# A change to a kernel

A Trainium2 kernel in raw Bass. Each change is traced through the code before it is run; then its result is given, and at the end why.

## The inputs

From the reference program:

~~~python
D_MODEL = 1024
BATCH = 1
SEQ = 512
DEPTH = 1
DEC_BATCH = 1
DEC_SEQ = 32
PAST_LEN = 1024
CHUNK = 64
D_MIX = D_MODEL
D_MLSTM = D_MIX // 2
D_RET = D_MIX - D_MLSTM
H_M = 4
H_R = 4
DH_M = D_MLSTM // H_M
DH_R = D_RET // H_R
D_FF = ((8 * D_MODEL // 3 + 255) // 256) * 256
D_IN = 4 * D_MLSTM + 4 * D_RET + 2 * H_M
ROPE_BASE = 10000.0
EPS = 1e-6
GN_EPS = 1e-5
LOG_GAMMA = np.log(1.0 - 2.0 ** (-5.0 - np.arange(H_R))).astype(np.float32)
kernel_name = "hymba_mlstm_retention_macaron_stream_step"
_drawn_inputs = setup_inputs
def setup_inputs(seed: int = 0) -> dict:
    key = jax.random.key(seed)
    ks = jax.random.split(key, 24)
    nrm = jax.random.normal
    gain = lambda k, d: 1.0 + 0.02 * nrm(k, (DEPTH, d), jnp.float32)
    b_gates = jnp.concatenate([
        0.1 * nrm(ks[10], (DEPTH, H_M), jnp.float32),
        jnp.linspace(3.0, 6.0, H_M, dtype=jnp.float32)[None, :] + 0.1 * nrm(ks[11], (DEPTH, H_M), jnp.float32)], axis=-1)
    return {
        "x_prompt": nrm(ks[0], (BATCH, SEQ, D_MODEL), jnp.float32),
        "x_sample": nrm(ks[1], (DEC_BATCH, DEC_SEQ, D_MODEL), jnp.float32),
        "state_mlstm_C": 0.1 * nrm(ks[2], (DEPTH, DEC_BATCH, H_M, DH_M, DH_M), jnp.float32),
        "state_mlstm_n": 0.1 * nrm(ks[3], (DEPTH, DEC_BATCH, H_M, DH_M), jnp.float32),
        "state_mlstm_m": 0.5 * nrm(ks[4], (DEPTH, DEC_BATCH, H_M), jnp.float32),
        "state_ret_R": 0.1 * nrm(ks[5], (DEPTH, DEC_BATCH, H_R, DH_R, DH_R), jnp.float32),
        "g_ffn1": gain(ks[6], D_MODEL),
        "w_ffn1_gate": nrm(ks[7], (DEPTH, D_MODEL, D_FF), jnp.float32) * D_MODEL ** -0.5,
        "w_ffn1_up": nrm(ks[8], (DEPTH, D_MODEL, D_FF), jnp.float32) * D_MODEL ** -0.5,
        "w_ffn1_down": nrm(ks[9], (DEPTH, D_FF, D_MODEL), jnp.float32) * D_FF ** -0.5,
        "g_mix": gain(ks[12], D_MODEL),
        "w_in": nrm(ks[13], (DEPTH, D_MODEL, D_IN), jnp.float32) * D_MODEL ** -0.5,
        "b_gates": b_gates,
        "g_gn_mlstm": gain(ks[14], D_MLSTM),
        "g_gn_ret": gain(ks[15], D_RET),
        "w_out": nrm(ks[16], (DEPTH, D_MIX, D_MODEL), jnp.float32) * D_MIX ** -0.5,
        "g_ffn2": gain(ks[17], D_MODEL),
        "w_ffn2_gate": nrm(ks[18], (DEPTH, D_MODEL, D_FF), jnp.float32) * D_MODEL ** -0.5,
        "w_ffn2_up": nrm(ks[19], (DEPTH, D_MODEL, D_FF), jnp.float32) * D_MODEL ** -0.5,
        "w_ffn2_down": nrm(ks[20], (DEPTH, D_FF, D_MODEL), jnp.float32) * D_FF ** -0.5,
        "g_final": 1.0 + 0.02 * nrm(ks[21], (D_MODEL,), jnp.float32),
    }
def setup_inputs(seed=0):
    import zlib
    import numpy as np
    out = dict(_drawn_inputs(seed))
    spreads = {}
    factors = {'g_ffn1': 3.336, 'g_gn_mlstm': 8.0, 'g_gn_ret': 7.545, 'g_ffn2': 8.0, 'g_final': 2.743}
    for name, (base, spread) in spreads.items():
        noise = np.random.default_rng([zlib.crc32(name.encode()), seed]).standard_normal(out[name].shape)
        drawn = base * np.exp(spread * noise) if base else spread * noise
        out[name] = __import__('jax').numpy.asarray(drawn.astype(out[name].dtype))
    for name, factor in factors.items():
        out[name] = (out[name] * factor).astype(out[name].dtype)
    return out
~~~

## The kernel

This version passes the check below. Parts that the changes do not touch are left out, as marked.

~~~python
from contextlib import ExitStack
import numpy as np
import concourse.bass as bass
from concourse import mybir
ALU = mybir.AluOpType
ACT = mybir.ActivationFunctionType
F32 = mybir.dt.float32
F32R = mybir.dt.float32r
P = 128
H = 4
EPS = 1e-6
GN_EPS = 1e-5
# ... lines 13 to 15 left out
def shape_tables(tp, ts):
# ... lines 17 to 32 left out
    assert table.shape == (P, 2 * t + 8 * P + 8)
    return table
def hybrid_trunk_step(nc, x_prompt, x_sample, state_mlstm_C, state_mlstm_n, state_mlstm_m, state_ret_R,
# ... lines 36 to 39 left out
    TP, D = x_prompt.shape[1], x_prompt.shape[2]
    TS = x_sample.shape[1]
    T = TP + TS
    TH = T // 2
    DT = D // P
    F = w_ffn1_gate.shape[2]
    FT = F // P
    NC = TP // P
    CH = [slice(c * P, (c + 1) * P) for c in range(NC)] + [slice(TP, T)]
    V1 = P + 1
    assert D == 8 * P and T % 2 == 0 and TH <= 512 and TP == 512 and TS == 32
    STD = 4
    PAIRS = (range(0, 8), range(8, 18))
    FC, F0 = (12, FT - 12), (0, 12)
    DOWN_K = [[(0, 6), (6, 12)], [(0, 5), (5, FT - 12)]]
    UNITS_F, TILES_F = 2 * STD + 4 * DT, 2 * STD + 2 * DT
    U_F1 = 0
    U_GATE = U_F1 + UNITS_F
    U_IN = U_GATE + 1
    U_OUT = U_IN + 8 * H
    U_F2 = U_OUT + DT
    U_END = U_F2 + UNITS_F
# ... lines 62 to 67 stand in the diff
    LAST_CHUNKS = [(2, 3, NC), (0, 1)]
    LAST_COLS = [slice(2 * P, T), slice(0, 2 * P)]
    DVE_COLS, ACT_COLS = slice(0, 5 * P), slice(5 * P, D)
    RAW = 4
    T_F1 = 0
    T_GATE = T_F1 + TILES_F
    T_IN = T_GATE + 1
    T_OUT = T_IN + 8 * H
    T_F2 = T_OUT + DT
    T_STD = (T_F1, T_F2)
    T_DOWN = [[t + 2 * STD + DT * c for c in range(2)] for t in T_STD]
    def down_unit(s):
        for n in range(2):
            for c in range(2):
                if U_DOWN[n][c] <= s < U_DOWN[n][c] + 2 * DT:
                    return n, c, s - U_DOWN[n][c]
        return None
    def k_tiles(s):
        unit = down_unit(s)
# ... lines 87 to 103 left out
    with ExitStack() as ctx:
        at = {"next": -(-nc.sbuf_base // 32) * 32}
        def sb(name, shape, dt=F32):
            handle = nc.alloc_sbuf_tensor_at(name, shape, dt, offset=at["next"])
            at["next"] += -(-int(np.prod(shape[1:])) * 4 // 32) * 32
            return handle
        def sem(name):
            return ctx.enter_context(nc.semaphore(name))
        xT = sb("xT", [P, DT, T])
# ... lines 113 to 118 left out
        sq_sum, ident = sum_ident[:, 0:T], sum_ident[:, T:T + P]
        ones = sb("ones", [P, P])
        gains = sb("gains", [P, 5 * DT])
        eps = sb("eps", [P, 1])
        unused = sb("unused", [P, 1])
        w_gates = sb("w_gates", [P, DT, 2 * H])
        row_small = sb("row_small", [H, 16])
        G_FFN1, G_MIX, G_FFN2, G_FINAL, G_GN = (DT * n for n in range(5))
        xg_region = at["next"]
        xg_hi = sb("xg_hi", [P, DT, T], F32R)
        xg_lo = sb("xg_lo", [P, DT, T], F32R)
        xg_end = at["next"]
        at["next"] = xg_region
        y_tok = sb("y_tok", [P, NC + 1, D])
        x_gain = sb("x_gain", [P, 2, T])
        rms_tok = sb("rms_tok", [P, 2, NC + 1])
        rms_bias = sb("rms_bias", [P, NC + 1])
        assert at["next"] <= xg_end
        at["next"] = stage_region = xg_end
        x_tok = sb("x_tok", [P, NC + 1, D])
        gain_rows = sb("gain_rows", [5 * DT, P])
        x_squared = sb("x_squared", [P, D])
# ... lines 141 to 146 stand in the diff
        h_lo = sb("h_lo", [P, FC[0], T], F32R)
        gate_n = sq
        h_f = sb("h_f", [P, T])
        x_op_hi = sb("x_op_hi", [P, 3, KH, TH], F32R)
        x_op_lo = sb("x_op_lo", [P, 3, KH, TH], F32R)
        w_src = sb("w_src", [P, BLOCKS - 1, KH, P])
        kept_region = at["next"]
        kept = sb("kept", [P, 2, 4, TH])
        pair_gate = sq, rstd
        pair_h = h_f, sq_sum
        ffn_end = at["next"]
        at["next"] = kept_region + 4 * TH * 4
        gate_s = sb("gate_s", [P, T])
        gate_r = sb("gate_r", [P, T])
        assert at["next"] <= ffn_end
        at["next"] = xg_region
        x_late_hi = sb("x_late_hi", [P, 4, KH, TH], F32R)
        x_late_lo = sb("x_late_lo", [P, 4, KH, TH], F32R)
        assert at["next"] <= xg_end
        at["next"] = h_region + STD * T * 4
        x_hat = sb("x_hat", [P, DT, T])
        assert at["next"] <= h_region + FC[0] * T * 4
        at["next"] = h_region + (FC[0] + STD) * T * 4
        x_sum = sb("x_sum", [P, 4, KH, TH])
        assert at["next"] <= h_region + 2 * FC[0] * T * 4
# ... lines 172 to 182 left out
        assert at["next"] <= y_ret_end
# ... lines 184 to 210 left out
        assert at["next"] <= after_y_f
# ... lines 212 to 221 left out
        assert at["next"] <= nc.sbuf_usable_end, (at["next"], nc.sbuf_usable_end, ffn_end, mixer_end)
# ... lines 223 to 229 left out
        dense = [ctx.enter_context(nc.psum_tensor(f"dense{n}", [P, 2, 512], F32)) for n in range(2)]
        X = ctx.enter_context(nc.psum_tensor("core_banks", [P, 4, 512], F32))
# ... lines 232 to 274 left out
            return ap.rearrange("p (a b) -> p a b", a=2)
        x_loaded = [sem(f"x_loaded{c}") for c in range(NC + 1)]
        x_end_loaded = sem("x_end_loaded")
        gains_loaded = sem("gains_loaded")
        half_loaded = [sem(f"half_loaded{n}") for n in range(2)]
        half_hi = [sem(f"half_hi{n}") for n in range(2)]
        half_lo = [sem(f"half_lo{n}") for n in range(2)]
        consts_ready = sem("consts_ready")
        gains_ready = sem("gains_ready")
        gains_moved = sem("gains_moved")
        w_loaded = [sem(f"w_loaded{n}") for n in range(RAW)]
        gates_loaded = sem("gates_loaded")
        gate_slots_zeroed = sem("gate_slots_zeroed")
        w_hi_ready = sem("w_hi_ready")
        w_lo_ready = sem("w_lo_ready")
        unit_done = sem("unit_done")
        x_moved = sem("x_moved")
        x_taken = sem("x_taken")
        x_taken_act = sem("x_taken_act")
# ... lines 294 to 299 stand in the diff
        xg_hi_ready = sem("xg_hi_ready")
        xg_lo_ready = sem("xg_lo_ready")
        norm_sums = sem("norm_sums")
        norm_root = sem("norm_root")
        rstd_ready = sem("rstd_ready")
        silu_ready = sem("silu_ready")
        silu_scaled = sem("silu_scaled")
        h_hi_ready = sem("h_hi_ready")
        h_lo_ready = sem("h_lo_ready")
        table_loaded = sem("table_loaded")
        mixer_consts = sem("mixer_consts")
        state_loaded = sem("state_loaded")
        bm_hi_ready = sem("bm_hi_ready")
        bm_split_ready = sem("bm_split_ready")
        gates_biased = sem("gates_biased")
        gates_ln = sem("gates_ln")
        gate_rows_ready = sem("gate_rows_ready")
        gate_cols_moved = sem("gate_cols_moved")
        gate_cols_ready = sem("gate_cols_ready")
# ... lines 319 to 372 left out
        act_step = sem("act_step")
        dve_step = sem("dve_step")
        pool_step = sem("pool_step")
        def chained(eng, s):
            count = [0]
            def link(ins):
                count[0] += 1
                ins.then_inc(s, 1)
                eng.wait_ge(s, count[0])
            return link
        def w_rows(w):
            return w[0].rearrange("(k p) n -> p k n", p=P)
        block = ctx.enter_context(nc.Block())
        @block.sync
        def _(sp):
            def load_x(c):
                if c == NC - 1:
                    sp.dma_start(x_tok[:, c, 0:D // 2], x_prompt[0, CH[c], 0:D // 2]).then_inc(x_loaded[c], 16)
                    sp.dma_start(x_tok[:, c, D // 2:D], x_prompt[0, CH[c], D // 2:D]).then_inc(x_end_loaded, 16)
# ... lines 392 to 398 stand in the diff
            load_x(2)
            sp.dma_start(w_raw[:, 0, 0:DT // 2, :], w_rows(w_ffn1_gate)[:, 0:DT // 2, 0:P]).then_inc(half_loaded[0], 16)
            load_x(3)
            sp.dma_start(w_raw[:, 1, 0:DT // 2, :], w_rows(w_ffn1_up)[:, 0:DT // 2, 0:P]).then_inc(half_loaded[1], 16)
            sp.dma_start(w_raw[:, 0, DT // 2:DT, :], w_rows(w_ffn1_gate)[:, DT // 2:DT, 0:P]).then_inc(w_loaded[0], 16)
            sp.dma_start(w_raw[:, 1, DT // 2:DT, :], w_rows(w_ffn1_up)[:, DT // 2:DT, 0:P]).then_inc(w_loaded[1], 16)
            sp.dma_start(row_small[:, 0:1], b_gates[0, 0:H].rearrange("(h a) -> h a", a=1)).then_inc(gates_loaded, 16)
            sp.dma_start(row_small[:, 1:2], b_gates[0, H:2 * H].rearrange("(h a) -> h a", a=1)).then_inc(gates_loaded, 16)
            sp.dma_start(row_small[:, 2:3], state_mlstm_m[0, 0].rearrange("(h a) -> h a", a=1)).then_inc(gates_loaded, 16)
            def load(i, s, step, source, nk):
                if s >= RAW:
                    sp.wait_ge(w_lo_ready, s - RAW + 1 + step * i)
                sp.dma_start(w_raw[:, s % RAW, 0:nk, :], source).then_inc(w_loaded[s % RAW], 16)
            def load_pair(n, p, w):
                e, P_ = p % 2, pair_index(n, p)
                a = pair_tile(p) * P
                quarter = lambda k, m: w[:, KH * k:KH * (k + 1), a + m * P:a + (m + 1) * P]
                blocks = ((0, quarter(0, 0)), (1, quarter(0, 1)), (3, quarter(1, 0)), (4, quarter(0, 1)), (5, quarter(1, 1)))
                for o, view in blocks:
                    if p - 2 in PAIRS[p >= PAIRS[1][0]]:
                        sp.wait_ge(block_lo, BLOCKS * (P_ - 2) + o + 1)
                    elif e == 0:
                        if p == 0:
                            sp.wait_ge(unit_done, U_STD[n] + 1)
                        else:
                            sp.wait_ge(block_lo, BLOCKS * (P_ - 2) + o + 1)
                    else:
                        sp.wait_ge(w_lo_ready, units_before(n, 0 if p == 1 else 1))
                    sp.dma_start(source(e, o), view).then_inc(block_loaded[e][o], 16)
            def load_down(n, c, u, w):
# ... lines 429 to 431 left out
                if u < RAW:
                    P_ = pair_index(n, PAIRS[c][-1])
                    sp.wait_ge(block_lo, BLOCKS * P_ + (2, BLOCKS, 6, 6)[s % RAW])
                load(0, s, 0, w[:, F0[c] + a:F0[c] + b, j * P:(j + 1) * P], b - a)
            def ffn(n, w_gate, w_up, w_down):
                gate_v, up_v, down_v = w_rows(w_gate), w_rows(w_up), w_rows(w_down)
                for u in range(0 if n else 2, 2 * STD):
                    load(0, U_STD[n] + u, 0, (gate_v, up_v)[u % 2][:, :, (u // 2) * P:(u // 2 + 1) * P], DT)
                    if n == 0 and u == 3:
                        sp.dma_start(w_gates[:, :, :], w_rows(w_in)[:, :, 8 * H * P:8 * H * P + 2 * H]).then_inc(gates_loaded, 16)
# ... lines 442 to 451 left out
            for h in range(2 * H):
# ... lines 453 to 455 left out
                if h == 0:
                    sp.wait_ge(unit_done, U_GATE)
                    sp.dma_start(table[:, :], tables[:, :]).then_inc(table_loaded, 16)
                    sp.dma_start(state_in[:, 0:H, 0:P], state_mlstm_C[0, 0].rearrange("h d e -> d h e")).then_inc(state_loaded, 16)
                    sp.dma_start(state_in[:, H:2 * H, 0:P], state_ret_R[0, 0].rearrange("h d e -> d h e")).then_inc(state_loaded, 16)
                    for hh in range(H):
                        sp.dma_start(state_in[:, hh, P:V1], state_mlstm_n[0, 0, hh].rearrange("(d a) -> d a", a=1)).then_inc(state_loaded, 16)
# ... lines 463 to 465 left out
            sp.wait_ge(states_ready, 2 * H)
            stores = 0
            for state, C_out, n_out, R_out in ((state_p, C_prompt, n_prompt, R_prompt), (state_s, C_sample, n_sample, R_sample)):
                sp.dma_start(C_out[0, 0].rearrange("h d e -> d h e"), state[:, 0:H, 0:P]).then_inc(stored, 16)
                sp.dma_start(R_out[0, 0].rearrange("h d e -> d h e"), state[:, H:2 * H, 0:P]).then_inc(stored, 16)
                for hh in range(H):
                    sp.dma_start(n_out[0, 0, hh].rearrange("(d a) -> d a", a=1), state[:, hh, P:V1]).then_inc(stored, 16)
                stores += 2 + H
            for out_m, t in ((m_prompt, M_OUT), (m_sample, M_OUT + 1)):
                sp.dma_start(out_m[0, 0].rearrange("(h a) -> h a", a=1), row_small[:, t:t + 1]).then_inc(stored, 16)
                stores += 1
            sp.wait_ge(stored, 16 * stores)
            ffn(1, w_ffn2_gate, w_ffn2_up, w_ffn2_down)
            for c in (2, 3, NC, 0, 1):
                sp.wait_ge(y_done[c], 1 if c >= 2 else 2)
                if c < NC:
                    sp.dma_start(y_prompt[0, CH[c], :], y_tok[:, c, :]).then_inc(stored, 16)
                else:
                    sp.dma_start(y_sample[0, :, :], y_tok[0:TS, c, :]).then_inc(stored, 16)
            sp.wait_ge(stored, 16 * (stores + NC + 1))
        @block.tensor
        def _(pe):
# ... lines 488 to 513 left out
            def tile_free(t, i=0, step=0):
                if t < 2:
                    pe.wait_ge(x_taken, len(X_BY_DVE) - 2 * (1 - t))
# ... lines 517 to 519 left out
            def norm_sums_of(n):
                if n:
                    pe.wait_ge(sq_added, DT * n)
                else:
                    pe.wait_ge(x_rstd_ready, 1)
                    out = whole(X[:, 0:2, :])
                    for c in range(NC + 1):
                        n_c = P if c < NC else TS
                        last = nc.tensor.transpose(out[:, CH[c]], x_rstd[0:n_c, c:c + 1].broadcast_to([n_c, P]), ident[0:n_c, 0:n_c])
# ... lines 529 to 647 left out
            def turn_out(i, j):
# ... lines 649 to 652 left out
                for c in range(NC):
                    nc.tensor.transpose(X[:, b, CH[c]], x_gain[:, j % 2, CH[c]], ident[:, :])
                nc.tensor.transpose(X[0:TS, b + 1, 0:P], x_gain[:, j % 2, TP:T], ident[:, :]).then_inc(out_turned, 1)
# ... lines 656 to 676 left out
            def column_sums(out, source, chunks):
                for c in chunks:
                    n = P if c < NC else TS
                    last = nc.tensor.matmul(out[0:n, c:c + 1], source[:, CH[c]], ones[:, 0:1], start=True, stop=True)
                return last
            def turn_last(part):
# ... lines 683 to 685 left out
                for c in LAST_CHUNKS[part]:
                    out = X[:, 2, CH[c]] if c < NC else X[0:TS, 3, 0:P]
                    last = nc.tensor.transpose(out, x_gain[:, j % 2, CH[c]], ident[:, :])
                last.then_inc(out_turned, 1)
            def sum_last(part):
                if part == 0:
                    pe.wait_ge(last_summed, 1)
                else:
                    pe.wait_ge(rms_bias_ready, 1)
                    pe.wait_ge(sq_ready, DT * 3 + 1)
                column_sums(final_sum(part), sq, LAST_CHUNKS[part]).then_inc(final_sums, 1)
            def turn_dummies(n):
                for _ in range(n):
                    nc.tensor.transpose(X[:, 1, 0:P], ident[:, :], ident[:, :])
            pe.wait_ge(consts_ready, 2)
            turn_dummies(WARM_UP)
            for c, half in X_PIECES:
                if (c, half) == (2, 0):
                    pe.wait_ge(gains_loaded, 16 * 6)
# ... lines 705 to 713 stand in the diff
                    for k in range(DT // 2):
                        j = half * DT // 2 + k
# ... lines 716 to 721 stand in the diff
                return projected(h, what)[:, cols]
            def step_scores(h):
                if h >= H:
                    pe.wait_ge(rotated, 2 * (h - H) + 2)
                pe.wait_ge(evicted, T_IN + 4 * h + 3)
                if h:
                    pe.wait_ge(normed, h)
                    pe.wait_ge(normed_act, h)
                else:
                    pe.wait_ge(past_ready, 1)
                if h:
                    pe.wait_ge(y_ready, h)
                for c in range(NC):
                    nc.tensor.transpose(X[:, 0, CH[c]], p(h, 1, CH[c]), ident[:, :])
                for c in range(NC):
                    nc.tensor.transpose(X[:, 1, CH[c]], p(h, 2, CH[c]), ident[:, :])
                nc.tensor.transpose(X[:, 2, 0:P], sample_block(h, 1), ident[:, :])
                nc.tensor.transpose(X[:, 2, P:2 * P], sample_block(h, 2), ident[:, :])
                for c in range(NC):
                    nc.tensor.matmul(X[:, 3, CH[c]], p(h, 1, CH[c]), p(h, 0, CH[c]), start=True, stop=True)
                nc.tensor.matmul(X[:, 2, 2 * P:2 * P + TS], sample_block(h, 1), p(h, 0, CH[NC]),
# ... lines 743 to 765 left out
            def step_turn(h):
# ... lines 767 to 769 left out
                for c in range(NC):
                    nc.tensor.transpose(flat[:, CH[c]], o_tok[:, c, :], ident[:, :])
                nc.tensor.transpose(flat[:, TP:TP + P], o_tok[:, NC, :], ident[:, :]).then_inc(turned, 1)
# ... lines 773 to 779 left out
            def gate_columns():
                pe.wait_ge(gate_rows_ready, 1)
                for c in range(NC):
                    nc.tensor.transpose(X[:, 2, c * 64:(c + 1) * 64], row_cols[:, CH[c]], ident[0:64, 0:64])
                nc.tensor.transpose(X[0:TS, 2, NC * 64:(NC + 1) * 64], row_cols[:, TP:T], ident[0:64, 0:64])
# ... lines 785 to 842 left out
        def _(act):
            link = chained(act, act_step)
# ... lines 845 to 863 left out
            def square(j, norm):
                act.wait_ge(sq_added, DT * (norm - 1) + j)
                nc.scalar.activation(sq[:, :], xT[:, j, :], ACT.Square).then_inc(sq_ready, 1)
            def normed_hi(i, j, t, g, step):
# ... lines 868 to 870 left out
                nc.scalar.activation(xg_hi[:, j + step * i, :], xT[:, j + step * i, :], ACT.Copy,
                                     scale=gains[:, bass.ds(g + j + step * i, 1)]).then_inc(xg_hi_ready, 1)
            def root(n):
# ... lines 874 to 877 left out
                nc.scalar.activation(rstd[:, :].rearrange("p (a b) -> p a b", a=2), X[:, 0:2, 0:TH], ACT.Sqrt, scale=1.0 / D,
# ... lines 879 to 917 left out
            def copy_product(n, p, o):
                e, P_ = p % 2, pair_index(n, p)
                act.wait_ge(product_done, BLOCKS * P_ + o + 1)
                nc.scalar.activation(kept[:, e, KEPT.index(o), :], pair_banks(e)[BANK[o]], ACT.Copy).then_inc(product_copied, 1)
# ... lines 922 to 990 left out
            def down(n, c):
                for j in range(DT):
# ... lines 993 to 1009 left out
                    else:
# ... lines 1011 to 1014 left out
                        nc.scalar.activation(x_gain[:, j % 2, :], xT[:, j, :], ACT.Copy,
                                             scale=gains[:, G_FINAL + j:G_FINAL + j + 1]).then_inc(x_gained, 1)
            def last_part(part):
                cols, chunks = LAST_COLS[part], LAST_CHUNKS[part]
                if part:
                    act.wait_ge(early_sums, 1)
                    nc.scalar.activation(rms_bias[:, 0:2], final_sum(1)[:, 8:10], ACT.Identity, scale=1.0 / D, bias=eps[:, :])\
# ... lines 1022 to 1024 left out
                nc.scalar.activation(x_gain[:, (DT - 1) % 2, cols], xT[:, DT - 1, cols], ACT.Copy,
# ... lines 1026 to 1029 left out
                if part:
                    for c in chunks:
                        last = nc.scalar.activation(rms_tok[:, 0, c:c + 1], final_sum(1)[:, c:c + 1], ACT.Sqrt, scale=1.0 / D,
                                                    bias=rms_bias[:, c:c + 1])
                else:
                    nc.scalar.activation(rms_tok[:, 0, 2:4], final_sum(0)[:, 2:4], ACT.Sqrt, scale=1.0 / D, bias=eps[:, :])
                    last = nc.scalar.activation(rms_tok[0:TS, 0, NC:NC + 1], final_sum(0)[0:TS, NC:NC + 1], ACT.Sqrt, scale=1.0 / D,
                                                bias=eps[0:TS, :])
                last.then_inc(final_root, 1)
                act.wait_ge(final_rstd, part + 1)
                act.wait_ge(out_taken, DT + part)
                for c, cols in ((3, slice(0, D)),) if part == 0 else ((0, ACT_COLS), (1, ACT_COLS)):
                    nc.scalar.activation(y_tok[:, c, cols], y_tok[:, c, cols], ACT.Copy, scale=rms_tok[:, 1, c:c + 1])\
                        .then_inc(y_done[c], 1)
            for n, g in enumerate((g_ffn1, g_mix, g_ffn2)):
                nc.scalar.dma_start(gain_rows[n * DT:(n + 1) * DT, :], g[0].rearrange("(k p) -> k p", p=P)).then_inc(gains_loaded, 16)
            nc.scalar.dma_start(gain_rows[G_FINAL:G_FINAL + DT, :], g_final.rearrange("(k p) -> k p", p=P)).then_inc(gains_loaded, 16)
            nc.scalar.dma_start(gain_rows[G_GN:G_GN + H, :], g_gn_mlstm[0].rearrange("(k p) -> k p", p=P)).then_inc(gains_loaded, 16)
            nc.scalar.dma_start(gain_rows[G_GN + H:G_GN + 2 * H, :], g_gn_ret[0].rearrange("(k p) -> k p", p=P)).then_inc(gains_loaded, 16)
            act.wait_ge(consts_ready, 2)
            link(nc.scalar.activation(unused[:, :], eps[:, :], ACT.Square))
            def square_x(n, c):
                act.wait_ge(x_loaded[c], 16)
                if c == NC - 1:
# ... lines 1054 to 1061 stand in the diff
            act.wait_ge(gains_moved, 1)
            nc.scalar.activation(gains[:, :], X[:, 3, 0:5 * DT], ACT.Copy).then_inc(gains_ready, 1)
            act.wait_ge(x_moved, X_PIECES.index(X_BY_ACT) + 1)
            c, half = X_BY_ACT
            a = half * DT // 2
            nc.scalar.activation(xT[:, a:a + DT // 2, CH[c]], dense[c % 2][:, half, :].rearrange("p (k d) -> p k d", d=P), ACT.Copy)\
                .then_inc(x_taken_act, 1)
            def half_to_hi(u):
                act.wait_ge(half_loaded[u], 16)
                nc.scalar.activation(w_hi[:, u, 0:DT // 2, :], w_raw[:, u, 0:DT // 2, :], ACT.Copy).then_inc(half_hi[u], 1)
            half_to_hi(0)
            for j in range(DT):
                act.wait_ge(x_taken, len(X_BY_DVE) - (j < DT // 2))
                if j == DT // 2:
                    act.wait_ge(x_taken_act, 1)
                normed_hi(0, j, None, G_FFN1, 0)
                if j == 0:
                    half_to_hi(1)
                if j == 3:
# ... lines 1081 to 1116 left out
            def step_weights(h):
# ... lines 1118 to 1120 left out
                for c in range(NC + 1):
                    n = P if c < NC else TS
                    last = nc.scalar.activation(weights[0:n, CH[c]], weights_arg[0:n, CH[c]], ACT.Exp,
# ... lines 1124 to 1128 left out
                for c in range(NC + 1):
                    if h:
                        source = row_all[:, h % 2, CH[c]]
                    else:
                        source = X[:, 2, CH[c]] if c < NC else X[:, 3, 0:TS]
                    last = nc.scalar.activation(past[:, CH[c]], source, ACT.Exp, bias=m_prev_all[:, h, c:c + 1])
# ... lines 1135 to 1138 left out
            link(nc.scalar.activation(unused[:, :], eps[:, :], ACT.Exp))
            act.wait_ge(gates_biased, 1)
            link(nc.scalar.activation(rows[:, E_ROW, :], rows[:, F_ROW, :], ACT.Abs))
            link(nc.scalar.activation(rows[:, LF_ROW, :], rows[:, E_ROW, :], ACT.Exp, scale=-1.0))
            nc.scalar.activation(rows[:, E_ROW, :], rows[:, LF_ROW, :], ACT.Ln, bias=ones[0:H, 0:1]).then_inc(gates_ln, 1)
            link(nc.scalar.activation(unused[:, :], eps[:, :], ACT.Exp))
# ... lines 1145 to 1186 left out
        def _(dve):
            link = chained(dve, dve_step)
# ... lines 1189 to 1201 left out
            def normed_lo(i, j, norm, g, step):
                dve.wait_ge(xg_hi_ready, DT * norm + j + 1 + step * i)
                nc.vector.scalar_tensor_tensor(
                    xg_lo[:, j + step * i, :], xT[:, j + step * i, :], gains[:, bass.ds(g + j + step * i, 1)],
# ... lines 1206 to 1232 left out
            def sum_t2(n, p):
# ... lines 1234 to 1238 left out
                nc.vector.tensor_tensor(source(e, 2), source(e, 1), source(e, 5), ALU.add).then_inc(pair_summed, 1)
            def sum_t4(n, p):
# ... lines 1241 to 1243 left out
                nc.vector.tensor_tensor(source(e, 6), source(e, 2), source(e, 3), ALU.add).then_inc(pair_summed, 1)
# ... lines 1245 to 1264 left out
            def make_x_hat(n, norm, j):
                g = (G_FFN1, None, G_FFN2)[norm] + j
                nc.vector.scalar_tensor_tensor(x_hat[:, j, :], xT[:, j, :], gains[:, g:g + 1], rstd[:, :], ALU.mult, ALU.mult)\
                    .then_inc(x_made, 1)
            def make_x_sum(n, k):
                x11, x12, x21, x22 = (x_source(0), x_source(3), x_hat[:, 0:KH, TH:T], x_source(6))
                a, b, op = ((x21, x22, ALU.subtract), (x11, x_source(1), ALU.add), (x11, x21, ALU.add),
# ... lines 1272 to 1274 left out
            def gate_first(n, p, Q):
# ... lines 1276 to 1280 left out
                nc.vector.tensor_tensor(pair_gate[0][:, 0:TH], pair_banks(0)[2], kept[:, 0, 0, :], ALU.add).then_inc(pair_gate_made, 1)
            def gate_second(n, p):
                dve.wait_ge(product_copied, 4 * pair_index(n, p) + 4)
                nc.vector.tensor_tensor(pair_gate[1][:, TH:T], kept[:, 0, 3, :], kept[:, 0, 1, :], ALU.add).then_inc(pair_gate_made, 1)
# ... lines 1285 to 1288 left out
            def up_first(n, p):
# ... lines 1290 to 1296 left out
                nc.vector.tensor_tensor(pair_h[0][:, 0:TH], pair_banks(1)[2], kept[:, 1, 0, :], ALU.add).then_inc(pair_up_taken, 1)
# ... lines 1298 to 1301 left out
            def up_second(n, p):
                dve.wait_ge(product_copied, 4 * pair_index(n, p) + 4)
                nc.vector.tensor_tensor(pair_h[1][:, TH:T], kept[:, 1, 3, :], kept[:, 1, 1, :], ALU.add)
# ... lines 1305 to 1427 left out
            def down(n, c, norm):
                for j in range(DT):
# ... lines 1430 to 1442 left out
                    if n and c and j == DT - 1:
# ... lines 1444 to 1446 left out
                        scale_last(2, slice(0, D))
                        last_residual(1, bank_of(t))
                        scale_last(NC, slice(0, D))
# ... lines 1450 to 1459 left out
                    nc.vector.tensor_tensor(sq[:, :], xT[:, j, :], xT[:, j, :], ALU.mult).then_inc(sq_ready, 1)
                    if n == 0 and j == DT - 1:
                        dve.wait_ge(sq_ready, DT)
                        nc.vector.tensor_tensor(sq_sum[:, :], sq_sum[:, :], sq[:, :], ALU.add).then_inc(sq_added, 1)
# ... lines 1464 to 1467 left out
            def add_residual(s, unit_step, i, j, tile, factor, step):
                dve.wait_ge(unit_done, s + 1 + unit_step * i)
                x = split_cols(xT[:, j + step * i, :])
                nc.vector.scalar_tensor_tensor(x, halves(tile), factor, x, ALU.mult, ALU.add).then_inc(evicted, 1)
            def last_residual(part, tile):
                cols, j = LAST_COLS[part], DT - 1
                dve.wait_ge(last_part_done, part + 1)
                nc.vector.scalar_tensor_tensor(xT[:, j, cols], tile[:, part, 0:cols.stop - cols.start], 0.5, xT[:, j, cols],
                                               ALU.mult, ALU.add).then_inc(last_part_taken, 1)
                dve.wait_ge(last_part_taken, part + 1)
                dve.wait_ge(sq_added, DT * 3 - 1)
                nc.vector.tensor_tensor(sq[:, cols], xT[:, j, cols], xT[:, j, cols], ALU.mult).then_inc(sq_ready, 1)
                if part == 0:
                    dve.wait_ge(sq_ready, DT * 3)
                    nc.vector.tensor_tensor(sq[:, cols], sq[:, cols], sq_sum[:, cols], ALU.add).then_inc(last_summed, 1)
# ... lines 1483 to 1489 left out
                    last = nc.vector.tensor_copy(y_tok[0:TS, NC, j * P:(j + 1) * P], X[0:TS, 3, 0:P])
                last.then_inc(out_taken, 1)
                dve.wait_ge(final_root, part + 1)
                last = nc.vector.reciprocal(rms_tok[:, 1, a:a + 2], rms_tok[:, 0, a:a + 2])
                if NC in chunks:
                    last = nc.vector.reciprocal(rms_tok[0:TS, 1, NC:NC + 1], rms_tok[0:TS, 0, NC:NC + 1])
                last.then_inc(final_rstd, 1)
            def scale_last(c, cols):
                part = int(c in LAST_CHUNKS[1])
                n = P if c < NC else TS
                dve.wait_ge(final_rstd, part + 1)
                dve.wait_ge(out_taken, DT + part)
                nc.vector.tensor_scalar(y_tok[0:n, c, cols], y_tok[0:n, c, cols], rms_tok[0:n, 1, c:c + 1], None, ALU.mult)\
                    .then_inc(y_done[c], 1)
            for c, half in X_BY_DVE:
                dve.wait_ge(x_moved, X_PIECES.index((c, half)) + 1)
                if c < NC:
                    tiles = dense[c % 2][:, half, :].rearrange("p (k d) -> p k d", d=P)
# ... lines 1508 to 1515 stand in the diff
                                        ALU.subtract).then_inc(half_lo[u], 1)
            half_to_lo(0)
            for j in range(DT):
                normed_lo(0, j, 0, G_FFN1, 0)
                if j == 0:
                    half_to_lo(1)
                if j == 3:
                    for u in range(2):
# ... lines 1524 to 1531 stand in the diff
                    return nc.vector.tensor_tensor(split_cols(out), halves(bank_of(t)), split_cols(rstd[:, :]), ALU.mult)
                return nc.vector.scalar_tensor_tensor(split_cols(out), halves(bank_of(t)), scale, split_cols(rstd[:, :]),
                                                      ALU.mult, ALU.mult)
            def take_rotated(t, n):
                if n:
                    dve.wait_ge(rotated, n)
                else:
                    dve.wait_ge(tables_scaled, 1)
                tile = halves(bank_of(t))
                nc.vector.tensor_tensor(split_cols(rot[:, 0, :]), tile, split_cols(table[:, COS:COS + T]), ALU.mult)
                for a, b in ((0, 64), (64, 0)):
                    last = nc.vector.tensor_tensor(split_cols(rot[a:a + 64, 1, :]), tile[b:b + 64],
                                                   split_cols(table[b:b + 64, SIN:SIN + T]), ALU.mult)
                last.then_inc(evicted, 1)
            def gate_rows_start():
                dve.wait_ge(unit_done, U_GATE + 1)
                tile = halves(bank_of(T_GATE))
                nc.vector.tensor_tensor(split_cols(rows[:, I_ROW, :]), tile[0:H], split_cols(rstd[0:H, :]), ALU.mult)
# ... lines 1550 to 1555 left out
                nc.vector.scalar_tensor_tensor(rows[:, I_ROW, :], rows[:, I_ROW, :], row_small[:, 0:1], rows[:, E_ROW, :],
                                               ALU.add, ALU.add)
                nc.vector.scalar_tensor_tensor(rows[:, F_ROW, :], rows[:, F_ROW, :], row_small[:, 1:2], rows[:, LF_ROW, :],
                                               ALU.add, ALU.add).then_inc(gates_biased, 1)
                nc.vector.tensor_scalar(row_small[:, M_PREV:M_PREV + 1], row_small[:, 2:3], 0.0, None, ALU.mult)
                nc.vector.tensor_copy(row_small[:, M_PREV + NC:M_PREV + NC + 1], row_small[:, 2:3])
            def gate_rows_end():
                dve.wait_ge(gates_ln, 1)
                r = lambda n, cols=slice(0, T): rows[:, n, cols]
                link(nc.vector.scalar_tensor_tensor(r(LF_ROW), r(F_ROW), 0.0, r(E_ROW), ALU.min, ALU.subtract))
                nc.vector.tensor_tensor_scan(r(M_ROW, slice(0, TP)), r(LF_ROW, slice(0, TP)), r(I_ROW, slice(0, TP)), 0.0,
                                             ALU.add, ALU.max)
                nc.vector.tensor_tensor_scan(r(M_ROW, CH[NC]), r(LF_ROW, CH[NC]), r(I_ROW, CH[NC]), row_small[:, 2:3],
                                             ALU.add, ALU.max)
                for c in range(NC + 1):
                    n = P if c < NC else TS
                    last = nc.vector.tensor_tensor_scan(r(B_ROW, CH[c]), ones[0:H, 0:n], r(LF_ROW, CH[c]), 0.0, ALU.mult, ALU.add)
                link(last)
# ... lines 1574 to 1601 left out
            def step_states(h):
# ... lines 1603 to 1605 left out
                add = lambda c: X[:, 0 if c < 3 else 1, (c % 3) * V1:(c % 3 + 1) * V1]
                def kept(c, n):
                    if h < H:
                        return past[:, CH[c].stop - 1:CH[c].stop]
                    return float(np.exp(LOG_GAMMA[h - H] * np.float32(n)))
                sample_in = state_in[:, h, :]
                nc.vector.scalar_tensor_tensor(state_s[:, h, :], sample_in, kept(NC, TS), X[:, 1, V1:2 * V1], ALU.mult, ALU.add)
                link(nc.vector.tensor_copy(chain[:, 0, :], add(0)))
                for c in range(1, NC):
                    out = chain[:, c, :] if c < NC - 1 else state_p[:, h, :]
                    last = nc.vector.scalar_tensor_tensor(out, chain[:, c - 1, :], kept(c, P), add(c), ALU.mult, ALU.add)
                    if c < NC - 1:
                        link(last)
                last.then_inc(states_ready, 1)
            def step_norm(h):
# ... lines 1621 to 1631 left out
                link(last)
# ... lines 1633 to 1638 left out
                link(last)
                if h < H:
                    link(nc.vector.reciprocal(inv, den))
                    link(nc.vector.tensor_tensor(var, mean_var[:, :, 1], inv, ALU.mult))
                    link(nc.vector.tensor_tensor(var, var, inv, ALU.mult))
                    nc.vector.tensor_scalar(var, var, GN_EPS, None, ALU.add).then_inc(var_ready, 1)
                    dve.wait_ge(root_ready, h + 1)
                    link(nc.vector.tensor_tensor(scale, root, inv, ALU.mult))
                else:
                    nc.vector.tensor_scalar(var, mean_var[:, :, 1], GN_EPS, None, ALU.add).then_inc(var_ready, 1)
                    dve.wait_ge(root_ready, h + 1)
                    link(nc.vector.tensor_copy(scale, root))
                nc.vector.scalar_tensor_tensor(shift, mean_var[:, :, 0], -1.0, scale, ALU.mult, ALU.mult).then_inc(shift_ready, 1)
                dve.wait_ge(shift_ready, h + 1)
                for c in range(ACT_CHUNKS[0]):
                    last = nc.vector.tensor_scalar(o_tok[:, c, :], mixed(c), scale[:, c:c + 1], shift[:, c:c + 1],
                                                   ALU.mult, ALU.add)
# ... lines 1656 to 1664 left out
            def step_arg(h):
# ... lines 1666 to 1673 left out
                nc.vector.tensor_tensor(grid(weights_arg[:, 0:TP]), grid(row), m, ALU.add)
                nc.vector.tensor_tensor(weights_arg[0:TS, TP:T], row_end, mask[0:TS, 0:TS], ALU.add).then_inc(arg_ready, 1)
# ... lines 1676 to 1710 left out
            step_norm(2 * H - 1)
            step_y(2 * H - 1)
            dve.wait_ge(y_hi_ready, 2 * H)
            nc.vector.tensor_tensor(y_lo(2 * H - 1), y_f[:, :], y_hi(2 * H - 1).bitcast(F32), ALU.subtract).then_inc(y_lo_ready, 1)
            split_lo(0, U_OUT + 3, 0)
            for j in range(3):
                add_residual(U_OUT + j, 0, 0, j, out_tile(j), 1.0, 0)
            for j in range(DT):
                if j > 1:
                    split_lo(0, U_OUT + j + 2, 0)
                if j > 2:
                    add_residual(U_OUT + j, 0, 0, j, out_tile(j), 1.0, 0)
                normed_lo(0, j, 2, G_FFN2, 0)
            ffn(1, 2)
        @block.gpsimd
        def _(pool):
            link = chained(pool, pool_step)
            def triangle(ap, pattern, op, fill, base=0, mult=1):
# ... lines 1729 to 1738 stand in the diff
                    link(nc.gpsimd.memset(sq_sum[:, :], 0.0))
                pool.wait_ge(sq_ready, DT * (norm - 1) + j + 1 + step * i)
                if not reset:
                    pool.wait_ge(sq_added, DT * (norm - 1) + j + step * i)
                nc.gpsimd.tensor_tensor(sq_sum[:, :], sq_sum[:, :], sq[:, :], ALU.add).then_inc(sq_added, 1)
            def add_blocks(n, p, w):
                e, P_ = p % 2, pair_index(n, p)
                a = pair_tile(p) * P
                quarter = lambda k, m: w_rows(w)[:, KH * k:KH * (k + 1), a + m * P:a + (m + 1) * P]
                pool.wait_ge(block_loaded[e][1], 16 * (P_ // 2 + 1))
                nc.gpsimd.dma_start(source(e, 1), quarter(0, 0), accum_op=ALU.add).then_inc(block_summed[e][1], 16)
                pool.wait_ge(block_loaded[e][4], 16 * (P_ // 2 + 1))
                nc.gpsimd.dma_start(source(e, 4), quarter(1, 1), accum_op=ALU.add).then_inc(block_summed[e][4], 16)
            def ffn(n, norm, w_gate, w_up):
                for p in range(NP):
                    add_blocks(n, p, (w_gate, w_up)[p % 2])
                pool.wait_ge(pair_h_lo, NP * (n + 1))
                for j in range(DT - 1):
                    add_square(0, j, norm + 1, 0, reset=j == 0)
                    if n == 0 and j == DT - 2:
                        pool.wait_ge(unit_done, U_GATE - 3)
# ... lines 1760 to 1766 stand in the diff
            link(nc.gpsimd.memset(mask[:, :], 0.0))
            link(triangle(mask[:, :], [[1, P]], ALU.is_ge, -1e30, mult=-1))
            link(nc.gpsimd.memset(sel[:, :, :], 1.0))
            link(triangle(sel[:, :, :], [[-1, H], [0, P]], ALU.is_equal, 0.0))
            nc.gpsimd.memset(row_cols[:, :], 0.0)
            nc.gpsimd.memset(scores[:, TP:T], 0.0)
            nc.gpsimd.memset(k_tail[:, NC, :], 0.0)
            nc.gpsimd.memset(v_tok[:, NC, 0:P], 0.0)
            nc.gpsimd.memset(o_tok[:, NC, :], 0.0)
            nc.gpsimd.memset(neg_m_exp[:, :, :], 1.0)
            nc.gpsimd.memset(v_tok[:, :, P:V1], 1.0)
            nc.gpsimd.memset(small[:, 0, :], 1.0)
            nc.gpsimd.memset(mean_var[:, :, :], 0.0)
            nc.gpsimd.memset(small[:, 6, :], -0.5)
            nc.gpsimd.memset(state_in[:, H:2 * H, P:V1], 0.0).then_inc(mixer_consts, 1)
            def step_q_past(h):
                if h < H:
                    pool.wait_ge(past_ready, h + 1)
# ... lines 1785 to 1814 left out
            for h in range(2 * H):
                for u in range(4):
                    if h == 1 and u == 3:
                        spread_row(3)
                    if h >= H and u < 2:
                        pool.wait_ge(evicted, T_IN + 4 * h + u + 1)
                        nc.gpsimd.tensor_tensor(projected(h, u), rot[:, 0, :], rot[:, 1, :], ALU.add).then_inc(rotated, 1)
# ... lines 1822 to 1837 left out
_INS = ['x_prompt', 'x_sample', 'state_mlstm_C', 'state_mlstm_n', 'state_mlstm_m', 'state_ret_R', 'g_ffn1',
        'w_ffn1_gate', 'w_ffn1_up', 'w_ffn1_down', 'g_mix', 'w_in', 'b_gates', 'g_gn_mlstm', 'g_gn_ret', 'w_out',
        'g_ffn2', 'w_ffn2_gate', 'w_ffn2_up', 'w_ffn2_down', 'g_final']
def kernel(**inputs):
# ... lines 1842 to 1845 left out
    xp, xs = inputs['x_prompt'].shape, inputs['x_sample'].shape
# ... lines 1847 to 1860 left out
~~~

## The check

Each version is built for the chip and then run in the instruction-level simulator with its race detector on. The run must end, and the outputs must be finite and agree with the reference within bounds. A version can fail by a data race, a semaphore race, a deadlock, NaN or inf, wrong values, a read of memory that it has not written, or a refusal by the build. The simulator fills memory that was never written with NaN and refuses most reads of bytes that still belong to an earlier tile. The race detector takes semaphore waits and drains, with what follows from them, as order. Queue order serves between TensorE's matmuls and transposes, except in the row-tile case below; on another engine it does not order a compute instruction's write after an earlier compute instruction's read, whatever the distance. It also counts as data races, when nothing orders them, two engines on one PSUM bank and 32-partition quadrant, reads included; two matmuls from different row tiles of one tiling mode into one bank and quadrant; and two Pool instructions in which different Q7 cores both read or both write the same 16 partitions, the cores being counted from each operand's start partition. A wait on an engine's compute instruction covers its earlier compute instructions. Most reads of SBUF or PSUM bytes last written under another tensor's name are refused, padding included.

## Change 1, to the kernel above

~~~diff
--- before.py
+++ after.py
@@ -62,6 +62,10 @@
     U_STD = (U_F1, U_F2)
     U_DOWN = [[u + 2 * STD + 2 * DT * c for c in range(2)] for u in U_STD]
     X_ORDER = (0, 1, NC, 2, 3)
+    SAMPLE_PARTS = P // TS
+    SAMPLE_COLS = D // SAMPLE_PARTS
+    SAMPLE_TURNS = SAMPLE_COLS // P
+    assert TS * SAMPLE_PARTS == P and SAMPLE_TURNS * P * SAMPLE_PARTS == D
     X_PIECES = [(c, half) for c in X_ORDER for half in ((0, 1) if c < NC else (0,))]
     X_BY_ACT = (2, 1)
     X_BY_DVE = [piece for piece in X_PIECES if piece != X_BY_ACT]
@@ -141,6 +145,7 @@
         x_sums = sb("x_sums", [P, NC + 1])
         x_rstd = sb("x_rstd", [P, NC + 1])
         minus_half = sb("minus_half", [P, NC + 1])
+        sample_pick = sb("sample_pick", [P, TS])
         at["next"] = stage_region
         h_region = at["next"]
         h_hi = sb("h_hi", [P, FC[0], T], F32R)
@@ -294,6 +299,8 @@
         x_summed = sem("x_summed")
         x_mean_ready = sem("x_mean_ready")
         x_rstd_ready = sem("x_rstd_ready")
+        sample_summed = sem("sample_summed")
+        picks_ready = sem("picks_ready")
         evicted = sem("evicted")
         sq_ready = sem("sq_ready")
         sq_added = sem("sq_added")
@@ -392,7 +399,8 @@
                 elif c < NC:
                     sp.dma_start(x_tok[:, c, :], x_prompt[0, CH[c], :]).then_inc(x_loaded[c], 16)
                 else:
-                    sp.dma_start(x_tok[0:TS, c, :], x_sample[0, :, :]).then_inc(x_loaded[c], 16)
+                    sp.dma_start(x_tok[:, c, 0:SAMPLE_COLS], x_sample[0].rearrange("t (q d) -> (t q) d", q=SAMPLE_PARTS))\
+                        .then_inc(x_loaded[c], 16)
             load_x(0)
             load_x(1)
             load_x(NC)
@@ -705,9 +713,8 @@
                     nc.tensor.transpose(X[:, 3, 0:5 * DT], gain_rows[:, :], ident[0:5 * DT, 0:5 * DT]).then_inc(gains_moved, 1)
                 pe.wait_ge(x_end_loaded if (c, half) == (NC - 1, 1) else x_loaded[c], 16)
                 if c == NC:
-                    for j in range(DT):
-                        last = nc.tensor.transpose(X[:, 2, j * TS:(j + 1) * TS], x_tok[0:TS, c, j * P:(j + 1) * P],
-                                                   ident[0:TS, 0:TS])
+                    for j in range(SAMPLE_TURNS):
+                        last = nc.tensor.transpose(X[:, 2, j * P:(j + 1) * P], x_tok[:, c, j * P:(j + 1) * P], ident[:, :])
                 else:
                     if c >= 2:
                         pe.wait_ge(x_taken, X_BY_DVE.index((c - 2, half)) + 1)
@@ -716,6 +723,10 @@
                         last = nc.tensor.transpose(dense[c % 2][:, half, k * P:(k + 1) * P], x_tok[:, c, j * P:(j + 1) * P],
                                                    ident[:, :])
                 last.then_inc(x_moved, 1)
+            pe.wait_ge(picks_ready, 1)
+            pe.wait_ge(x_summed, X_ORDER.index(NC) + 1)
+            nc.tensor.matmul(X[0:TS, 0, 0:1], sample_pick[:, :], x_sums[:, NC:NC + 1], start=True, stop=True)\
+                .then_inc(sample_summed, 1)
             turn_dummies(KEEP_WARM)
             ffn(0, 0)
             def p(h, what, cols):
@@ -1054,8 +1065,8 @@
                     act.wait_ge(x_end_loaded, 16)
                 if n:
                     act.wait_ge(x_summed, n)
-                r = P if c < NC else TS
-                nc.scalar.activation(x_squared[0:r, :], x_tok[0:r, c, :], ACT.Square, accum_out=x_sums[0:r, c:c + 1])\
+                n_cols = D if c < NC else SAMPLE_COLS
+                nc.scalar.activation(x_squared[:, 0:n_cols], x_tok[:, c, 0:n_cols], ACT.Square, accum_out=x_sums[:, c:c + 1])\
                     .then_inc(x_summed, 1)
             for n, c in enumerate(X_ORDER[:-1]):
                 square_x(n, c)
@@ -1508,8 +1519,9 @@
                     a = half * DT // 2
                     nc.vector.tensor_copy(xT[:, a:a + DT // 2, CH[c]], tiles).then_inc(x_taken, 1)
                 else:
-                    tiles = X[:, 2, 0:DT * TS].rearrange("p (k d) -> p k d", d=TS)
-                    nc.vector.tensor_copy(xT[:, :, CH[c]], tiles).then_inc(x_taken, 1)
+                    tiles = X[:, 2, 0:SAMPLE_COLS].rearrange("p (j t q) -> p j q t", t=TS, q=SAMPLE_PARTS)
+                    nc.vector.tensor_copy(xT[:, :, CH[c]].rearrange("p (q j) t -> p j q t", j=SAMPLE_TURNS), tiles)\
+                        .then_inc(x_taken, 1)
             def half_to_lo(u):
                 dve.wait_ge(half_hi[u], 1)
                 nc.vector.tensor_tensor(w_lo[:, u, 0:DT // 2, :], w_raw[:, u, 0:DT // 2, :], w_hi[:, u, 0:DT // 2, :].bitcast(F32),
@@ -1524,8 +1536,11 @@
                         dve.wait_ge(w_hi_ready, u + 1)
                         nc.vector.tensor_tensor(w_lo[:, u, DT // 2:DT, :], w_raw[:, u, DT // 2:DT, :],
                                                 w_hi[:, u, DT // 2:DT, :].bitcast(F32), ALU.subtract).then_inc(w_lo_ready, 1)
+            dve.wait_ge(sample_summed, 1)
+            nc.vector.tensor_scalar(x_rstd[0:TS, NC:NC + 1], X[0:TS, 0, 0:1], 1.0 / D, EPS, ALU.mult, ALU.add)\
+                .then_inc(x_mean_ready, 1)
             dve.wait_ge(x_summed, NC + 1)
-            nc.vector.tensor_scalar(x_rstd[:, :], x_sums[:, :], 1.0 / D, EPS, ALU.mult, ALU.add).then_inc(x_mean_ready, 1)
+            nc.vector.tensor_scalar(x_rstd[:, 0:NC], x_sums[:, 0:NC], 1.0 / D, EPS, ALU.mult, ALU.add).then_inc(x_mean_ready, 1)
             ffn(0, 0)
             def take(t, out, scale=None):
                 if scale is None:
@@ -1729,10 +1744,13 @@
                 return nc.gpsimd.affine_select(out=ap, in_=ap, compare_op=op, fill=fill, base=base, pattern=pattern,
                                                channel_multiplier=mult)
             link(nc.gpsimd.memset(ident[:, :], 0.0))
-            link(nc.gpsimd.memset(x_sums[:, :], 0.0))
+            link(nc.gpsimd.memset(x_rstd[:, :], 1.0))
             link(triangle(ident[:, :], [[-1, P]], ALU.not_equal, 1.0))
             nc.gpsimd.memset(ones[:, :], 1.0).then_inc(consts_ready, 1)
             nc.gpsimd.memset(eps[:, :], EPS).then_inc(consts_ready, 1)
+            link(nc.gpsimd.memset(sample_pick[:, :], 1.0))
+            link(triangle(sample_pick[:, :], [[-SAMPLE_PARTS, TS]], ALU.is_ge, 0.0))
+            triangle(sample_pick[:, :], [[SAMPLE_PARTS, TS]], ALU.is_ge, 0.0, base=SAMPLE_PARTS - 1, mult=-1).then_inc(picks_ready, 1)
             def add_square(i, j, norm, step, reset=False):
                 if reset:
                     pool.wait_ge(norm_sums, norm)
@@ -1760,7 +1778,7 @@
                         nc.gpsimd.memset(w_hi[:, U_GATE % 4, :, :].bitcast(F32), 0.0).then_inc(gate_slots_zeroed, 1)
             link(nc.gpsimd.memset(sq_sum[:, :], 0.0))
             link(nc.gpsimd.memset(minus_half[:, :], -0.5))
-            pool.wait_ge(x_mean_ready, 1)
+            pool.wait_ge(x_mean_ready, 2)
             nc.gpsimd.tensor_tensor(x_rstd[:, :], x_rstd[:, :], minus_half[:, :], ALU.pow).then_inc(x_rstd_ready, 1)
             ffn(0, 0, w_ffn1_gate, w_ffn1_up)
             pool.wait_ge(unit_done, U_GATE)
~~~

### Trace

1. The hunks, in order.
- Constants: SAMPLE_PARTS = 128//32 = 4, SAMPLE_COLS = 1024//4 = 256, SAMPLE_TURNS = 2, and an assert.
- `sample_pick` [128, 32] is added after `minus_half`.
- Semaphores `sample_summed` and `picks_ready` are added.
- SP: the sample loads into `x_tok[:, 4, 0:256]` on 128 partitions instead of 32 rows of 1024.
- PE: two 128x128 transposes into X bank 2 instead of eight small ones.
- PE: a new matmul into `X[0:TS, 0, 0:1]` after the piece loop.
- ACT: the square covers 128 partitions by 256 columns for the sample chunk.
- DVE: the copy out of bank 2 is permuted.
- DVE: the mean is two instructions, one reading PSUM, each incrementing `x_mean_ready`.
- Pool: `x_rstd` is memset instead of `x_sums`, and `sample_pick` is built.
- Pool: its wait on `x_mean_ready` becomes 2.

2. Constants. `assert TS * SAMPLE_PARTS == P` gives 32*4 = 128, and the other product is 2*128*4 = 1024 = D. Both hold, and D, P and TS are defined above.

3. Space and overlap of `sample_pick`. From `stage_region`: x_tok 5*1024*4 = 20480, gain_rows 512, x_squared 4096, which makes 25088. Three [P, 5] tensors take 32 bytes each, giving 25184. `sample_pick` occupies 25184..25312. h_hi starts at the same base and takes 12*544*4 = 26112 bytes, so the new tensor stays inside h_hi's span and no total grows. Later owners of these bytes include h_hi tile 11 (23936..26112) and x_hat tile 7 (8704 + 7*2176 = 23936). Could either be written before the matmul has read `sample_pick`? `make_x_hat` reads `rstd`. ACT's root reads X[:, 0:2] after PE's norm transposes, and PE issues those after `pe.wait_ge(x_rstd_ready, 1)`. That count comes from Pool's pow behind `x_mean_ready` 2, whose first increment is the DVE instruction behind `sample_summed`, the matmul's own increment. The chain runs from the matmul's end to rstd, and a gated h needs rstd too. The waits inside the h writers are partly left out, but the neighbouring `x_rstd` bytes need the same chain.

4. The load. `"t (q d) -> (t q) d"` with q=4: t steps 1024 and q steps 256 with count 4, so they merge into one step of 256 over 128 rows. Partition p = 4t+q then holds x[t, 256q : 256q+256]. Destination and source are both 128 by 256. One DMA raises `x_loaded[4]` by 16, as before. Does anything still read columns 256..1023 of chunk 4? The printed readers are the transpose (j*128 up to 256) and the square (`0:n_cols`, 256). Neither goes beyond what is loaded.

5. Transposes and the copy. Turn j writes X[d, 2, 128j + 4t + q] = x[t, 256q + 128j + d]. The feature tile is therefore k = 2q + j. The source view `"p (j t q) -> p j q t"` with t=32, q=4 infers j=2 and has steps 128, 1, 4. The destination view `"p (q j) t -> p j q t"` with j=2 has k = 2q + j, steps T, 2T, 1. First element j=0, q=0, t=0: k=0, feature d. Middle element j=1, q=2, t=5: PSUM column 128+20+2 = 150 holds x[5, 512+128+d], feature tile 5, and k = 2*2+1 = 5. Last element j=1, q=3, t=31: column 255, k=7. All agree. Each operand has partition plus three free dims, and every later dim stays inside the partition row, which is what the Trainium skill's SBUF page demands. The 256 columns of bank 2 are all written before `x_moved` rises.

6. The square. `x_squared[:, 0:256]` and `x_tok[:, 4, 0:256]` match, with `accum_out=x_sums[:, 4:5]` on 128 partitions. Every column of `x_sums` now gets all 128 rows, so dropping its memset leaves no unwritten byte. Scratch overwrites between squares keep `act.wait_ge(x_summed, n)`.

7. Does the matmul compute the right sums? First select: value p - 4t >= 0 is kept, else 0. Second: 3 - p + 4t >= 0 is kept. Kept rows are 4t..4t+3, for t=0 rows 0..3 and for t=31 rows 124..127. The output for t is the sum of four partial sums, that is the sum over 1024 features. K=128, M=32, N=1, both operands fp32, output in one bank at partition 0: legal. `start=True` sets its own group.

8. Waits before the matmul. `x_summed` order follows X_ORDER (0, 1, 4, 2, 3), index of NC is 2, so the wait is 3. The third square raises it from 2 to 3, and each square waits for the earlier count, so only those three increments can satisfy it. The square of chunk 2 may go on, and the last chunk writes column 3; the matmul reads column 4 only. `picks_ready` comes from the second select; the memset and first select are linked with waits, so the in-place chain is ordered.

9. PSUM banks around it. Bank 0 of X: the earlier printed PE users write dense, bank 1 (dummies), bank 2 and bank 3. After the matmul, KEEP_WARM dummies write bank 1 while DVE reads bank 0, a different bank. The next printed writer of bank 0 is the norm transposes, behind `x_rstd_ready`, which follows the DVE read through `x_mean_ready` 2. The K=32 transposes for the sample chunk come behind that same wait, so no row-tile overlap arises with this matmul. The target of `bank_of` is left out; it is used for the standard units and cannot be read here.

10. `x_mean_ready` and `x_rstd`. Two DVE increments, one engine, total 2; Pool waits for 2, and the only other printed use is gone. Is the pow reading written data? Column 4 rows 32..127 come from the memset of 1.0; rows 0..31 from the first tensor_scalar; columns 0..3 from the second. 1.0 to the power -0.5 is 1. Is DVE's write ordered after the Pool memset? DVE passes `sample_summed`, PE passed `picks_ready`, and Pool raised that after the linked memset. The two DVE writes are disjoint. A VectorE read of PSUM with immediate scalars is legal.

11. Deadlock. PE at the matmul waits on Pool's setup, which has no outside wait, and on ACT's first three squares, which need DMA and `consts_ready`. The ACT wait for `gains_moved` comes after these squares, and PE raises that inside the piece loop. DVE reaches its `sample_summed` wait after normed_lo and the w_lo work, whose inputs come from ACT and loads; PE's matmul needs nothing from DVE beyond the pieces' `x_taken`. Pool waits on DVE next. The cycle does not close. The last square's call site is left out, but DVE's wait of 5 stood there already.

12. Weighing. Layout, mask, counts and lifetimes all close, and no fault was found. The riskiest new access is the DVE read of `X[0:TS, 0, 0:1]` against PE's later norm transposes in bank 0, closed by `pool.wait_ge(x_mean_ready, 2)` followed by `pe.wait_ge(x_rstd_ready, 1)`. Residual doubt lies in the unseen bank choice of the first FFN units. The forecast is a pass.

Verdict before the run: it passes the check (chance of passing: 89 in 100).

### Result

The version passed the check. It also gave the right result on a Trainium2 chip.

## Why change 1 passed

A near version failed with a data race:

~~~text
PsumBankConflict: PSUM bank conflict (core 0): PE WRITE(core_banks) and the earlier Activation READ(core_banks) both use PSUM bank 7, partitions 0-31, and nothing orders them: the earlier instruction is Activation instruction #12 and engine PE is only synchronized with Activation instructions through #10.
Prior Instruction I-9924 : ACT Activation wait:S[gains_moved]>=1 out=[dt.float32@gains_57_set:[[40, 128], [1, 40]]] in=[dt.float32@core_banks_set+1536:[[2048, 128], [1, 40]], 0, 1, 0] func=ActivationFunctionType.Copy  update:S[gains_ready]++1
[cut]
~~~

From that version to this one:

~~~diff
--- before.py
+++ after.py
@@ -726,5 +726,5 @@
             pe.wait_ge(picks_ready, 1)
             pe.wait_ge(x_summed, X_ORDER.index(NC) + 1)
-            nc.tensor.matmul(X[0:TS, 3, 5 * DT:5 * DT + 1], sample_pick[:, :], x_sums[:, NC:NC + 1], start=True, stop=True)\
+            nc.tensor.matmul(X[0:TS, 0, 0:1], sample_pick[:, :], x_sums[:, NC:NC + 1], start=True, stop=True)\
                 .then_inc(sample_summed, 1)
             turn_dummies(KEEP_WARM)
@@ -1538,5 +1538,5 @@
                                                 w_hi[:, u, DT // 2:DT, :].bitcast(F32), ALU.subtract).then_inc(w_lo_ready, 1)
             dve.wait_ge(sample_summed, 1)
-            nc.vector.tensor_scalar(x_rstd[0:TS, NC:NC + 1], X[0:TS, 3, 5 * DT:5 * DT + 1], 1.0 / D, EPS, ALU.mult, ALU.add)\
+            nc.vector.tensor_scalar(x_rstd[0:TS, NC:NC + 1], X[0:TS, 0, 0:1], 1.0 / D, EPS, ALU.mult, ALU.add)\
                 .then_inc(x_mean_ready, 1)
             dve.wait_ge(x_summed, NC + 1)
~~~

The easiest place to break is the bank of the new one-column sum. The matmul waits only for `picks_ready` and `x_summed` 3, the third of ACT's squares. ACT then still has the square of chunk 2 and the `gains` copy out of `X[:, 3, 0:5 * DT]` to run. The near version wrote `X[0:TS, 3, 5 * DT:5 * DT + 1]`: disjoint columns, but the same bank and partitions 0-31 as that copy.

The message names the pair: PE's write against Activation #12, the `gains` copy, with PE synchronized only through #10, the third square.

The deciding rule is in the check, the message and the Trainium skill's PSUM page: two engines on one bank and 32-partition quadrant collide, whatever the columns.

Here `X[0:TS, 0, 0:1]` avoids it. No printed instruction touches that bank before the matmul. DVE's read follows `dve.wait_ge(sample_summed, 1)`, and the dummies go to bank 1. The next printed writers, the norm transposes, wait on `x_rstd_ready`, which Pool raises only after `pool.wait_ge(x_mean_ready, 2)`, so after DVE's read.

The permuted layout and the mask are confirmed by the outputs.

The trace in hindsight. The forecast was right. Step 9 decided it: it sorted the users of X by bank, found bank 0 free before the matmul, and closed DVE's read through `x_mean_ready` 2 and `x_rstd_ready`. It did not name ACT's `gains` read of bank 3, the hazard that the near version met, though step 11 placed that read after the squares. Steps 3, 9 and 11 left points on unprinted lines: the waits of the h writers, the target of `bank_of`, the call of the last square. The pass settles these for the simulator, and the chip gave the right result in its run.

To carry over. When a new matmul result is put into unused columns of a PSUM bank, list every other engine's pending reads and writes of that bank and quadrant, and check that the matmul's waits cover the last of them, not just an earlier instruction on that engine.
